# A change to a kernel

A Trainium2 kernel in Tile. Each change is traced through the code before it is run; then its result is given, and at the end why.

## The inputs

From the reference program:

~~~python
D_MODEL = 1024
BATCH = 1
SEQ = 1024
DEPTH = 1
CTX_LEN = 256
GRID_W = 64
W_LRU = 1024
LRU_HEADS = 16
LRU_HEAD_DIM = W_LRU // LRU_HEADS
CONV_W = 4
LRU_C = 8.0
W_FFT = 512
FFT_GROUPS = 4
FFT_GROUP_DIM = W_FFT // FFT_GROUPS
W_POOL = 512
POOL_WINDOWS = (2, 4, 8, 16)
POOL_GROUPS = len(POOL_WINDOWS)
POOL_GROUP_DIM = W_POOL // POOL_GROUPS
N_BRANCH = 3
IN_COLS = 2 * W_LRU + 2 * W_FFT + 2 * W_POOL + N_BRANCH * D_MODEL
SPLIT_POINTS = tuple(int(v) for v in np.cumsum([W_LRU, W_LRU, W_FFT, W_FFT, W_POOL, W_POOL]))
RMS_EPS = 1e-6
POS_BASE = 10000.0
kernel_name = "hybrid_rglru_fourier_pool_dit"
_first_inputs = setup_inputs
_narrow_inputs = setup_inputs
~~~

The reference program's inputs, by name, type and shape:

~~~text
x: float32 [1, 1024, 1024]
c: float32 [1, 1024]
ctx: float32 [1, 256, 1024]
c_ctx: float32 [1024]
norm_g: float32 [1, 1024]
ada_w: float32 [1, 1024, 3072]
ada_b: float32 [1, 3072]
w_in: float32 [1, 1024, 7168]
conv_w: float32 [1, 4, 1024]
conv_b: float32 [1, 1024]
lru_wa: float32 [1, 2, 16, 64, 64]
lru_ba: float32 [1, 2, 1024]
lru_wx: float32 [1, 2, 16, 64, 64]
lru_bx: float32 [1, 2, 1024]
lru_lam: float32 [1, 2, 1024]
fft_w: float32 [1, 4, 128, 128]
pool_w: float32 [1, 4, 128, 128]
pool_scale: float32 [1, 512]
proj_a: float32 [1, 1024, 1024]
proj_b: float32 [1, 512, 1024]
proj_c: float32 [1, 512, 1024]
w_out: float32 [1, 1024, 1024]
final_g: float32 [1024]
~~~

## The kernel

This version passes the check below. Parts that the changes do not touch are left out, as marked.

~~~python
from contextlib import ExitStack
import concourse.bass as bass
import concourse.tile as tile
from concourse import mybir
from concourse._compat import with_exitstack
F32 = mybir.dt.float32
F32R = mybir.dt.float32r
AF = mybir.ActivationFunctionType
ALU = mybir.AluOpType
D = 1024
T = 1024
TC = 256
NK = 8
HALF = 512
EPS = 1e-6
WINS = (2, 4, 8, 16)
O_NG, O_AB, O_CW, O_CB, O_BA, O_BX, O_LAM, O_PS = 0, 8, 32, 64, 72, 88, 104, 120
N_SMALL = 124
B_ULRU, B_ZLRU, B_UF, B_ZF, B_UP, B_ZP, B_G = 0, 8, 16, 20, 24, 28, 32
@with_exitstack
def tile_hybrid_mixer(
# ... lines 22 to 42 left out
    k_col: bass.AP,
    out: bass.AP,
    dbg=None,
):
# ... lines 47 to 69 stand in the diff
        return pacc.tile([128, 1024], F32, tag="acc", name=name)
# ... lines 71 to 79 stand in the diff
    def f(t):
        return t.bitcast(F32)
    def act(o, i, func=AF.Identity, **kw):
        S.activation(out=o, in_=i, func=func, **kw)
    def tt(o, a, b, op):
        V.tensor_tensor(o, a, b, op=op)
    def stt(o, a, s, b, op0, op1, **kw):
        V.scalar_tensor_tensor(o, a, s, b, op0=op0, op1=op1, **kw)
    def dump(name, ap):
        if dbg is not None and name in dbg:
            SP.dma_start(out=dbg[name], in_=ap)
    def split(hi, lo, src, eng="act", low="dve"):
        if eng == "act":
            S.copy(hi, src)
        elif eng == "pool":
            G.tensor_scalar(hi, src, 1.0, 0.0, op0=ALU.mult, op1=ALU.add)
        else:
            V.tensor_copy(hi, src)
        (G if low == "pool" else V).tensor_tensor(lo, src, f(hi), op=ALU.subtract)
    class Weight:
# ... lines 100 to 107 left out
        def low(self, eng):
            eng.tensor_tensor(self.lo, self.raw, f(self.hi), op=ALU.subtract)
            self.raw = None
        def ready(self, eng="act", low="dve"):
            if self.raw is not None:
                self.mk()
                split(self.hi, self.lo, self.raw, eng, low)
                self.raw = None
            return self
    class Queue:
# ... lines 118 to 120 left out
        def load(self, n):
            while len(self.made) < min(n, len(self.items)):
                key, src, shape, two = self.items[len(self.made)]
                self.made.append((key, Weight(key, src, shape, two)))
        def start(self):
            self.load(self.AHEAD)
        def get(self, key):
            for k, w in self.made:
                if k == key:
                    return w
            raise KeyError(key)
        def take(self, key, eng="act", ahead=1, low="dve"):
            assert self.items[self.pos][0] == key, (key, self.items[self.pos][0])
            self.load(self.pos + 1 + max(self.AHEAD, ahead))
            w = self.made[self.pos][1].ready(eng, low)
            for n in range(ahead):
                if self.pos + 1 + n < len(self.made):
                    self.made[self.pos + 1 + n][1].ready(eng, low)
            self.made[self.pos] = (key, None)
            self.pos += 1
            return w
    def mm3(o, pairs, first=True, last=True):
        n = len(pairs)
        for i, (wh, wl, xh, xl) in enumerate(pairs):
            PE.matmul(out=o, lhsT=wl, rhs=xh, start=first and i == 0, stop=False)
            PE.matmul(out=o, lhsT=wh, rhs=xl, start=False, stop=False)
            PE.matmul(out=o, lhsT=wh, rhs=xh, start=False, stop=last and i == n - 1)
    sml = const.tile([128, N_SMALL], F32, name="sml")
# ... lines 149 to 157 left out
    c8 = sc[:, 48:64]
    c4 = sc[:, 64:80]
    tmp = [sc[:, 80 + 16 * i:96 + 16 * i] for i in range(4)]
    rss = sc[:, 144:160]
    ht = {}
    ch = [None] * 2
    cl = [None] * 2
    def hs(k, h):
        return ht[k, h][:, 0:HALF], ht[k, h][:, HALF:T]
    def proj_half(o, w, h, ks=range(NK), **kw):
        mm3(o[:, h * HALF:(h + 1) * HALF],
            [(w.hi[:, k, :], w.lo[:, k, :]) + hs(k, h) for k in ks], **kw)
# ... lines 170 to 172 left out
    def item(key):
# ... lines 174 to 178 left out
        if key[:-1] == "bd":
            return key, bdw[n], (128, 4, 128), True
        if key[:-1] == "pa":
            return key, pa[n], KK, False
# ... lines 183 to 190 stand in the diff
    with tc.manual_schedule():
        later = []
        def flush():
            todo = later[:]
            later.clear()
            for t in todo:
                t()
# ... lines 198 to 202 left out
        SP.dma_start(out=sml, in_=small)
        SP.dma_start(out=edge, in_=k_edge)
        SP.dma_start(out=pos, in_=k_pos)
        xt = [f4(f"x{k}") for k in range(NK)]
# ... lines 207 to 215 stand in the diff
        SP.dma_start(out=sb[0], in_=cc[0:1, :].to_broadcast([128, 1024]))
        load_ada(0)
        wt["u0"] = Weight("wu0", in_block(B_ULRU))
        load_ada(1)
        wt["z0"] = Weight("wz0", in_block(B_ZLRU))
        load_ada(2)
        wt["z1"] = Weight("wz1", in_block(B_ZLRU + 1))
        load_ada(3)
        SP.dma_start(out=sb[1], in_=cc[1:2, :].to_broadcast([128, 1024]))
        load_ada(4)
        cx = []
        def add_pos(k, h0=0, h1=2):
            n = HALF // 64
            v = xt[k][:, h0 * HALF:h1 * HALF].rearrange("p (r c) -> p r c", c=64)
            m = (h1 - h0) * n
            if k < 4:
                e = pos[:, k * 16 + h0 * n:k * 16 + h1 * n].unsqueeze(2).to_broadcast([128, m, 64])
# ... lines 233 to 241 stand in the diff
        def warm_up(n):
            for _ in range(n):
                PE.matmul(out=pre_ps[:, 0:512], lhsT=warm[:, 0:128], rhs=warm, start=True, stop=True)
        def rstd_part(vs, pss):
            for v, ps in zip(vs, pss):
                act(v, ps, AF.Ln, scale=1.0 / D, bias=eps)
            for v in vs:
                act(v, v, AF.Exp, scale=-0.5)
        def dot_v(t, v, dst):
# ... lines 251 to 264 left out
        def xr(k, sl, eng):
            eng.tensor_tensor(xt[k][:, sl], xt[k][:, sl], rstd[:, sl], op=ALU.mult)
        def h_hi(k):
            sc_, sh_ = gsc[0][:, k:k + 1], shc[0][:, k:k + 1]
            for h in range(2):
                act(hs(k, h)[0], xt[k][:, H[h]], bias=sh_, scale=sc_)
            for h in range(2):
                act(xt[k][:, H[h]], xt[k][:, H[h]], bias=sh_, scale=sc_)
        def h_lo(k, eng):
            for h in range(2):
                hi, lo = hs(k, h)
                eng.tensor_tensor(lo, xt[k][:, H[h]], f(hi), op=ALU.subtract)
        def wave(k, names):
            for n in range(3):
# ... lines 279 to 286 stand in the diff
        def ctx_dot(m, eng):
            k, is_sh = m // 2, m % 2
            eng(ada_t.pop(k if is_sh else 8 + k), 1, (shc if is_sh else gsc)[1][:, k:k + 1])
        lam = sml[:, O_LAM:O_LAM + 16]
        t0, t1, t2, t3 = tmp
# ... lines 292 to 310 left out
        ps = [sm("ss0"), sm("ss1")]
# ... lines 312 to 333 left out
        V.tensor_copy(wt["u0"].mk(), wt["u0"].raw)
# ... lines 335 to 344 left out
        fix(1, 0)
        xr(1, FULL, V)
        xr(2, FULL, G)
        wt["z1"].ready("pool", "pool")
# ... lines 349 to 355 stand in the diff
        mod(2)
        h_lo(1, V)
        wave(1, ("u0", "z0"))
        wave(0, ("z1",))
        wave(1, ("z1",))
        act(sb[1], sb[1], AF.Silu)
        load_ada(5)
        dots = list(range(16))
        for k in range(2, NK):
            if k + 4 < NK:
                load_ada(k + 4)
            if k == 4:
                for i in range(2):
                    cx.append(f4(f"cx{i}", (128, 4, TC)))
                    SP.dma_start(out=cx[i], in_=cT[i])
            new_h(k)
            h_hi(k)
            if k < NK - 1:
                mod(k + 1)
# ... lines 375 to 394 left out
        psc = sm("ssc")
        rc = rstd[:, 0:TC]
        sq = junkg[0]
        def ctx_square():
            for i in range(2):
                act(junkg[i], cx[i].rearrange("p k t -> p (k t)"), AF.Square)
            G.tensor_tensor(sq, sq, junkg[1], op=ALU.add)
            for n in (2 * TC, TC):
                G.tensor_tensor(sq[:, 0:n], sq[:, 0:n], sq[:, n:2 * n], op=ALU.add)
        def ctx_sum():
            PE.matmul(out=psc[:, 0:TC], lhsT=ones, rhs=sq[:, 0:TC], start=True, stop=True)
        def ctx_scale(k):
            fix(k, 1)
            v = cx[k // 4][:, k % 4, :]
            stt(v, v, gsc[1][:, k:k + 1], rc, ALU.mult, ALU.mult)
            act(ch[k // 4][:, k % 4, :], v, bias=shc[1][:, k:k + 1])
        def ctx_low(k):
            v = cx[k // 4][:, k % 4, :]
            stt(cl[k // 4][:, k % 4, :], v, shc[1][:, k:k + 1], f(ch[k // 4])[:, k % 4, :], ALU.add, ALU.subtract)
        A = {}
        def preload(func):
            act(rss[:, 0:1], eps, func)
        def U(j, eng="pool", low="dve"):
            w = wt[f"u{j}"] = queue.take(f"u{j}", eng, 2, low)
            pacc_t[f"u{j}"] = acc(f"u{j}")
            for h in range(2):
                proj_half(pacc_t[f"u{j}"], w, h)
        def C(j):
            w = wt.pop(f"u{j}")
            o = pacc_t[f"c{j}"] = sm(f"c{j}")
            mm3(o[:, 0:TC], [(w.hi[:, k, :], w.lo[:, k, :], ch[k // 4][:, k % 4, :], cl[k // 4][:, k % 4, :])
                             for k in range(NK)])
        def Z(j, eng="pool"):
            w = queue.take(f"z{j}", eng)
            pacc_t[f"z{j}"] = acc(f"z{j}")
# ... lines 430 to 566 stand in the diff
            stt(t, t, 1.0, sbg, ALU.mult, ALU.mult, accum_out=gtc[:, d:d + 1])
            tt(gtc[:, d:d + 1], gtc[:, d:d + 1], sml[:, O_AB + 16 + d:O_AB + 17 + d], ALU.add)
        ops = {}
# ... lines 570 to 581 stand in the diff
            tt(a, c, a, ALU.subtract)
            tt(c, c, b, ALU.subtract)
            tt(d, d, c, ALU.subtract)
        def op_split(kk, eng="dve", low="pool"):
            for nm, src in zip(("T3", "T1", "T2", "T4"), quarters.pop(kk)):
# ... lines 587 to 622 stand in the diff
            def prep(self, i):
                x11, x12 = (self.raw[0][:, sl] for sl in H)
                x21, x22 = (self.raw[1][:, sl] for sl in H)
                if i == 0:
# ... lines 627 to 635 left out
                elif i == 4:
                    src = x12
                    G.tensor_tensor(src, src, self.s, op=ALU.subtract)
                elif i == 5:
                    src = x21
# ... lines 641 to 650 stand in the diff
                     for kk in range(4)])
            def evac(self, i):
                ps = self.ps.pop(i)[:, 0:HALF]
                if i < 2:
                    t = self.t[i] = f2(f"c{self.n}_{i}")
# ... lines 656 to 703 stand in the diff
                V.tensor_copy(u[:, 512:513], ue[:, 256:257])
                keep(f"UF{g}", u)
            return [sums, differences, cosines, sines]
        def pool(g, u):
            w = WINS[g]
            hw = w // 2
            st = [u]
# ... lines 711 to 719 stand in the diff
                return go
            def tail():
                cur = st[-1]
                sf = p1.tile([128, 16], F32, tag="t1", name=f"sf{g}")
# ... lines 724 to 731 left out
                if hw > 1:
                    ro = 15 + sum(x // 2 - 1 for x in WINS[:g])
                    tt(q[:, T - hw + 1:T], sf[:, 1:hw], edge[:, ro:ro + hw - 1], ALU.mult)
                    tt(q[:, T - hw + 1:T], q[:, T - hw + 1:T], u[:, T - hw + 1:T], ALU.subtract)
# ... lines 736 to 750 stand in the diff
                pairs.append(Pair(len(pairs), *todo[len(pairs)]))
            return pairs[n]
        def prep_to(n):
            nonlocal done
# ... lines 755 to 784 stand in the diff
        def y_split(j):
            yh[j], yl[j] = r4(f"yh{j}"), r4(f"yl{j}")
            split(yh[j], yl[j], yf[j])
# ... lines 788 to 803 stand in the diff
                if i == 0:
                    queue2.start()
                if i == 3:
                    queue2.get("pa0").ready()
                for j in ((0,), (1, 2), (3,), (4,), (5,))[i - 2] if i > 1 else ():
                    y_split(j)
# ... lines 810 to 823 stand in the diff
                    mm3(o[:, H[h]], [(w.hi[:, k, :], w.lo[:, k, :], yh[k][:, H[h]], yl[k][:, H[h]]) for k in ks],
                        first=0 in ks, last=NK - 1 in ks)
            flush()
            tt(g, g, o, ALU.mult)
        tabs = {}
        TW = (774, 1024, 512)
        def load_tabs():
            off = 0
            for n, wd in enumerate(TW):
                lo = f4(f"tf{n}", (128, wd))
                SP.dma_start(out=lo, in_=k_tab[:, off:off + wd])
                tabs[n] = lo
                off += wd
# ... lines 837 to 843 stand in the diff
                n, sl = 0, slice(b * 258, (b + 1) * 258)
            elif cls < 3:
                n, sl = 1, slice((cls - 1) * 512 + b * 256, (cls - 1) * 512 + (b + 1) * 256)
            else:
                n, sl = 2, slice(b * 256, (b + 1) * 256)
# ... lines 849 to 855 left out
        def group_dft():
            cg, fw = pq["cg"], pq["fw"]
            pq["h"], pq["l"] = [], []
            for n in range(2):
                ps = sm(f"pq{n}")
                PE.matmul(out=ps, lhsT=cg[:, n * 128:(n + 1) * 128], rhs=fw, start=True, stop=True)
                hi, lo = r2(f"pqh{n}"), r2(f"pql{n}")
# ... lines 863 to 866 left out
        def load_fold(g):
            w = fetch(f"UF{g}", f4(f"fo{g}"))
            fh, fl = r4(f"fh{g}"), r4(f"fl{g}")
            ex = p1.tile([128, 2, 128], F32R, tag="t1", name=f"ex{g}")
# ... lines 871 to 875 left out
        def S1(g):
            fh, fl, ex = ff.pop(("f", g))
            o, o2 = acc(f"s1_{g}"), sm(f"s1e_{g}")
            for b in range(8):
                n = b // 4
                ph, pl = pq["h"][n][:, g * 128:(g + 1) * 128], pq["l"][n][:, g * 128:(g + 1) * 128]
                sl = slice(b * 128, (b + 1) * 128)
# ... lines 883 to 885 left out
            ah, al = r4(f"ah{g}"), r4(f"al{g}")
            split(ah, al, o)
            xe = p1.tile([128, 2, 128], F32R, tag="t1", name=f"xe{g}")
            split(xe[:, 0, :], xe[:, 1, :], o2[:, 0:128])
# ... lines 890 to 902 stand in the diff
                    prs.append((ah[:, sl], al[:, sl]) + table(cls, b))
                if cls == 0:
# ... lines 905 to 913 stand in the diff
            cv = c[:, 0:512].rearrange("p (k e) -> p k e", e=2)
            tt(cv, cv, sv, ALU.add)
            z = fetch(f"ZF{g}", f4(f"zf{g}"))
            tt(y[:, 0:512], y[:, 0:512], z[:, 0:512], ALU.mult)
# ... lines 918 to 920 left out
        def load_poolw():
            raw = f4("pwf", (128, 512))
# ... lines 923 to 925 left out
        def load_pool(g):
# ... lines 927 to 929 left out
        def MP(g):
            ph, pl = ff.pop(("p", g))
            o = acc(f"mp{g}")
            sl = slice(g * 128, (g + 1) * 128)
# ... lines 934 to 945 left out
        split_tabs()
        load_poolw()
        load_fold(0)
        def run(keys):
# ... lines 950 to 956 stand in the diff
                sl = slice(h * HALF, (h + 1) * HALF)
                mm3(o[:, sl], [(w.hi[:, g0 + g, :], w.lo[:, g0 + g, :], ys[g][0][:, sl],
                                ys[g][1][:, sl]) for g in range(4)])
# ... lines 960 to 964 left out
        def gate_row(h):
            ps = sm(f"gt{h}")
            PE.matmul(out=ps, lhsT=ones, rhs=diag[h].rearrange("p d c -> p (d c)"), start=True, stop=True)
            S.copy(gtb[:, H[h]], ps)
        ident = p1.tile([128, 128], F32, tag="t1", name="ident")
        SP.dma_start(out=ident, in_=k_mat[:, 128:256])
# ... lines 971 to 998 left out
            if d > 4:
                load_wo(d - 5)
        mh, ml = [None] * 8, [None] * 8
# ... lines 1002 to 1008 stand in the diff
            woh[k], wol[k] = r4(f"woh{k}"), r4(f"wol{k}")
            split(woh[k], wol[k], raw, "act", "pool")
        for d in range(8):
# ... lines 1012 to 1022 left out
            g2, m = gates.pop((2, d)), macc[d]
# ... lines 1024 to 1026 left out
        dump("m2", f(ml[7]))
        fgt = f4("fgt")
        SP.dma_start(out=fgt, in_=fg.to_broadcast([128, 1024]))
        colt = f2("colt")
# ... lines 1031 to 1037 stand in the diff
                SP.dma_start(out=er[r * 64:(r + 1) * 64, :],
                             in_=k_row[2 * i + r:2 * i + r + 1, :].to_broadcast([64, 512]))
            G.tensor_tensor(xp[i][:, 0:512], xp[i][:, 0:512], er, op=ALU.add)
            G.tensor_tensor(xp[i][:, 512:1024], xp[i][:, 512:1024], colt, op=ALU.add)
# ... lines 1042 to 1044 left out
        def WO(i, ks, first, last):
            if first:
                po[i] = acc(f"o{i}")
            for h in range(2):
                sl = slice(h * HALF, (h + 1) * HALF)
                mm3(po[i][:, sl], [(mh[k][:, i * 128:(i + 1) * 128], ml[k][:, i * 128:(i + 1) * 128],
                                    woh[k][:, sl], wol[k][:, sl]) for k in ks], first=first, last=last)
        def finish(i):
# ... lines 1053 to 1056 left out
            for h in range(2):
                sl = slice(h * HALF, (h + 1) * HALF)
# ... lines 1059 to 1064 left out
            for h in range(2):
                sl = slice(h * HALF, (h + 1) * HALF)
# ... lines 1067 to 1122 left out
    th = lambda k: 2 * np.pi * ((t * k[None, :]) % 1024) / 1024
    ke, ko = 2 * np.arange(256), 2 * np.arange(256) + 1
    ke0 = 2 * np.arange(258)
    ce = np.cos(th(ke0))
# ... lines 1127 to 1129 left out
    co, se, so = np.cos(th(ko)), np.sin(th(ke)), np.sin(th(ko))
# ... lines 1131 to 1144 left out
    bd = np.zeros((8, 128, 4, 128), np.float32)
# ... lines 1146 to 1171 left out
def kernel(**inputs):
# ... lines 1173 to 1176 left out
    for name, a in zip(_NAMES, _layout(inputs)):
        arrays[f"in_{name}"] = a
        args.append(nc.dram_tensor(f"in_{name}", a.shape, mybir.dt.from_np(a.dtype), kind="ExternalInput").ap())
    args.append(nc.dram_tensor("out", (T, D), F32, kind="ExternalOutput").ap())
# ... lines 1181 to 1184 left out
~~~

## The check

Each version is built for the chip and then run in the instruction-level simulator with its race detector on. The run must end, and the outputs must be finite and agree with the reference within bounds. A version can fail by a data race, a semaphore race, a deadlock, NaN or inf, wrong values, a read of memory that it has not written, or a refusal by the build. The simulator fills memory that was never written with NaN and refuses most reads of bytes that still belong to an earlier tile. Tile gives a tile its slot at its first write; tiles of one tag take their slots in the order in which the code first writes them, while other ready work may be reordered; a deadlock over slots is found when the kernel is built.

## Change 1, to the kernel above

~~~diff
--- before.py
+++ after.py
@@ -47,23 +47,18 @@
     nc = tc.nc
     V, S, G, PE, SP = nc.vector, nc.scalar, nc.gpsimd, nc.tensor, nc.sync
     const = ctx.enter_context(tc.tile_pool(name="const", bufs=1))
-    p4 = ctx.enter_context(tc.tile_pool(name="p4", bufs=37))
-    p5 = ctx.enter_context(tc.tile_pool(name="p5", bufs=9))
-    p2 = ctx.enter_context(tc.tile_pool(name="p2", bufs=4))
+    p4 = ctx.enter_context(tc.tile_pool(name="p4", bufs=44))
+    p2 = ctx.enter_context(tc.tile_pool(name="p2", bufs=12))
     p1 = ctx.enter_context(tc.tile_pool(name="p1", bufs=3))
-    pacc = ctx.enter_context(tc.tile_pool(name="pacc", bufs=3, space=bass.MemoryType.PSUM))
+    pacc = ctx.enter_context(tc.tile_pool(name="pacc", bufs=2, space=bass.MemoryType.PSUM))
     pd = ctx.enter_context(tc.tile_pool(name="pd", bufs=1, space=bass.MemoryType.DRAM))
-    psm = ctx.enter_context(tc.tile_pool(name="psm", bufs=2, space=bass.MemoryType.PSUM))
+    psm = ctx.enter_context(tc.tile_pool(name="psm", bufs=4, space=bass.MemoryType.PSUM))
     def f4(name, shape=(128, 1024)):
         return p4.tile(list(shape), F32, tag="t4", name=name)
-    def f5(name, n=1280):
-        return p5.tile([128, n], F32, tag="t5", name=name)
     def f2(name, shape=(128, 512)):
         return p2.tile(list(shape), F32, tag="t2", name=name)
     def r4(name, shape=(128, 1024)):
         return p4.tile(list(shape), F32R, tag="t4", name=name)
-    def r5(name, n=1280):
-        return p5.tile([128, n], F32R, tag="t5", name=name)
     def r2(name, shape=(128, 512)):
         return p2.tile(list(shape), F32R, tag="t2", name=name)
     def acc(name):
@@ -71,9 +66,10 @@
     def sm(name):
         return psm.tile([128, 512], F32, tag="sm", name=name)
     kept = {}
-    def keep(key, t):
-        d = kept[key] = pd.tile([128, 1024], F32, tag="k_" + key, name="k_" + key)
-        SP.dma_start(out=d, in_=t)
+    def keep(key, t, part=slice(0, 1024)):
+        if key not in kept:
+            kept[key] = pd.tile([128, 1024], F32, tag="k_" + key, name="k_" + key)
+        SP.dma_start(out=kept[key][:, part], in_=t)
     def fetch(key, t):
         SP.dma_start(out=t, in_=kept.pop(key))
         return t
@@ -183,8 +179,7 @@
         if key[:-1] == "pb":
             return key, pb[n], KK, False
         return key, pc[n], KK, False
-    seq = ("u1 z2 z3 bd0 z4 g0 bd1 u2 z5 bd2 u3 z6 bd3 u4 z7 bd4 u5 g1 bd5 u6 g2 bd6 u7 g3 bd7 g4 "
-           "g5").split()
+    seq = "u1 z2 z3 u2 u3 u4 u5 u6 u7".split()
     queue = Queue([item(k) for k in seq])
     seq = ("pa0 pa1 pa2 pa3 pa4 pa5 pa6 pa7 pb0 pb1 pb2 pb3 pc0 pc1 pc2 pc3").split()
     queue2 = Queue([item(k) for k in seq])
@@ -207,9 +202,9 @@
         ada_t = {}
         def load_ada(k):
             for n in (8 + k, k):
-                ada_t[n] = f5(f"ada{n}", 1024) if n in (12, 13, 14, 15) else f4(f"ada{n}")
+                ada_t[n] = f4(f"ada{n}")
                 SP.dma_start(out=ada_t[n], in_=ada[n])
-        sb = [f5("sb0", 1024), f5("sb1", 1024)]
+        sb = [f4("sb0"), f4("sb1")]
         wt = {}
         for k in range(NK):
             SP.dma_start(out=xt[k], in_=xT[k])
@@ -233,9 +228,9 @@
             else:
                 e = pos[:, 64 + (k - 4) * 64:64 + (k - 3) * 64].unsqueeze(1).to_broadcast([128, m, 64])
             V.tensor_tensor(v, v, e, op=ALU.add)
-        rstd = f5("rstd", 1024)
+        rstd = f4("rstd")
         junk = p2.tile([128, 1024], mybir.dt.bfloat16, tag="t2", name="junk")
-        junkg = [f5("junkg0", 1024), f5("junkg1", 1024)]
+        junkg = [f4("junkg0"), f4("junkg1")]
         pre_ps = acc("warm")
         H = [slice(0, HALF), slice(HALF, T)]
         FULL = slice(0, T)
@@ -279,8 +274,10 @@
                 for nm in names:
                     w, o = wt[nm], pacc_t[nm]
                     for h in range(2):
-                        PE.matmul(out=o[:, H[h]], lhsT=(w.lo if n == 1 else w.hi)[:, k, :], rhs=hs(k, h)[n // 2],
+                        PE.matmul(out=bank(o, h), lhsT=(w.lo if n == 1 else w.hi)[:, k, :], rhs=hs(k, h)[n // 2],
                                   start=k == 0 and n == 0, stop=k == NK - 1 and n == 2)
+        def bank(o, h):
+            return o[h] if isinstance(o, list) else o[:, H[h]]
         def new_h(k):
             for h in range(2):
                 ht[k, h] = r4(f"h{k}_{h}")
@@ -349,7 +346,7 @@
         for k in range(3, NK):
             xr(k, FULL, G)
         h_lo(0, V)
-        pacc_t = {"u0": acc("u0"), "z0": acc("z0"), "z1": acc("z1")}
+        pacc_t = {"u0": acc("u0"), "z0": acc("z0"), "z1": [sm("z1a"), sm("z1b")]}
         wave(0, ("u0", "z0"))
         new_h(1)
         h_hi(1)
@@ -430,137 +427,152 @@
             for h in range(2):
                 proj_half(pacc_t[f"z{j}"], w, h)
         def ZA(j):
-            A["sz", j] = f4(f"sz{j}")
-            act(A["sz", j], pacc_t.pop(f"z{j}"), AF.Silu)
-        def conv_center(j, o, ps, n):
-            act(o, ps[:, 0:n], bias=sml[:, O_CB + j:O_CB + j + 1], scale=sml[:, O_CW + 16 + j:O_CW + 17 + j])
-        def conv_taps(j, o, ps, n):
-            cw = lambda i: sml[:, O_CW + i * 8 + j:O_CW + i * 8 + j + 1]
-            stt(o[:, 2:n], ps[:, 0:n - 2], cw(0), o[:, 2:n], ALU.mult, ALU.add)
-            stt(o[:, 1:n], ps[:, 0:n - 1], cw(1), o[:, 1:n], ALU.mult, ALU.add)
-            stt(o[:, 0:n - 1], ps[:, 1:n], cw(3), o[:, 0:n - 1], ALU.mult, ALU.add)
-        def CVL0(j):
-            A["xc", j] = f5(f"xc{j}")
-            conv_center(j, A["xc", j][:, TC:], pacc_t[f"u{j}"], T)
-        def CVL1(j):
-            conv_taps(j, A["xc", j][:, TC:], pacc_t.pop(f"u{j}"), T)
-        def CVL(j):
-            CVL0(j)
-            CVL1(j)
+            z = f4(f"sz{j}")
+            o = pacc_t.pop(f"z{j}")
+            if isinstance(o, list):
+                for h in range(2):
+                    act(z[:, H[h]], o[h], AF.Silu)
+            else:
+                act(z, o, AF.Silu)
+            keep(f"z{j}", z)
+        def conv_center(j, o, u, n):
+            act(o, u[:, 0:n], bias=sml[:, O_CB + j:O_CB + j + 1], scale=sml[:, O_CW + 16 + j:O_CW + 17 + j])
+        def conv_tap(j, o, u, n, i):
+            cw = sml[:, O_CW + i * 8 + j:O_CW + i * 8 + j + 1]
+            if i < 2:
+                stt(o[:, 2 - i:n], u[:, 0:n - 2 + i], cw, o[:, 2 - i:n], ALU.mult, ALU.add)
+            else:
+                stt(o[:, 0:n - 1], u[:, 1:n], cw, o[:, 0:n - 1], ALU.mult, ALU.add)
+        def conv(j, u):
+            xc = A["xc", j] = f4(f"xc{j}")
+            def last():
+                conv_tap(j, xc, u, T, 3)
+                if j % 2:
+                    keep(f"xc{j}", A.pop(("xc", j)))
+            return [lambda: conv_center(j, xc, u, T), lambda: conv_tap(j, xc, u, T, 0),
+                    lambda: conv_tap(j, xc, u, T, 1), last]
+        xcc = [f4(f"xcc{i}") for i in range(2)]
+        kxcc = pd.tile([128, 2048], F32, tag="k_xcc", name="k_xcc")
         def CVC(j):
-            xc = A["xc", j]
-            ps = pacc_t.pop(f"c{j}")
-            conv_center(j, xc[:, 0:TC], ps, TC)
-            conv_taps(j, xc[:, 0:TC], ps, TC)
-            xh, xl = A["xh", j], A["xl", j] = r5(f"xh{j}"), r5(f"xl{j}")
-            split(xh, xl, xc, "dve")
-        def CV(j):
-            CVL(j)
-            CVC(j)
-        def BD(j):
-            w = queue.take(f"bd{j}", "pool")
-            xh, xl = A.pop(("xh", j)), A.pop(("xl", j))
-            small_ps = None
-            for m, (dr, kind) in enumerate(((0, "r"), (0, "i"), (1, "r"), (1, "i"))):
-                o = acc(f"bd{j}_{m}")
-                if m % 2 == 0:
-                    small_ps = sm(f"bdc{j}_{m}")
-                oc = small_ps[:, (m % 2) * TC:(m % 2 + 1) * TC]
-                for lo, hi, dst in ((TC, TC + HALF, o[:, 0:HALF]), (TC + HALF, TC + T, o[:, HALF:T]), (0, TC, oc)):
-                    mm3(dst, [(w.hi[:, m, :], w.lo[:, m, :], xh[:, lo:hi], xl[:, lo:hi])])
-                g = A[kind, j, dr] = f5(f"{kind}{j}_{dr}")
-                bcol = (O_BA if kind == "r" else O_BX) + dr * 8 + j
-                bias = sml[:, bcol:bcol + 1]
-                lat = g[:, TC:] if dr == 0 else g[:, 0:T]
-                cxt = g[:, 0:TC] if dr == 0 else g[:, T:]
-                act(lat, o, AF.Sigmoid, bias=bias)
-                act(cxt, oc, AF.Sigmoid, bias=bias)
-        def IX(j):
-            xc = A.pop(("xc", j))
-            i0, i1 = A["i", j, 0], A["i", j, 1]
-            G.tensor_tensor(i0, i0, xc, op=ALU.mult)
-            G.tensor_tensor(i1[:, 0:T], i1[:, 0:T], xc[:, TC:], op=ALU.mult)
-            G.tensor_tensor(i1[:, T:], i1[:, T:], xc[:, 0:TC], op=ALU.mult)
-        def EXP(j):
-            for dr in range(2):
-                a = A["a", j, dr] = f5(f"a{j}_{dr}")
-                r = A["r", j, dr]
-                act(a, r, AF.Exp, scale=c8[:, dr * 8 + j:dr * 8 + j + 1])
-                act(r, r, AF.Tanh, scale=c4[:, dr * 8 + j:dr * 8 + j + 1])
-        def SQ(j):
-            for dr in range(2):
-                r = A["r", j, dr]
+            o = xcc[j // 4][:, (j % 4) * TC:(j % 4 + 1) * TC]
+            u = pacc_t.pop(f"c{j}")
+            conv_center(j, o, u, TC)
+            for i in (0, 1, 3):
+                conv_tap(j, o, u, TC, i)
+            if j % 4 == 3:
+                SP.dma_start(out=kxcc[:, (j // 4) * T:(j // 4 + 1) * T], in_=xcc[j // 4])
+        GATES = ((0, "r"), (1, "r"), (0, "i"), (1, "i"))
+        def lru(j):
+            t = {}
+            def weight(dr, kind):
+                n = 2 * dr + (kind == "i")
+                return t["wh"][:, n, :], t["wl"][:, n, :]
+            def bias(dr, kind):
+                b = (O_BA if kind == "r" else O_BX) + dr * 8 + j
+                return sml[:, b:b + 1]
+            def col(v, dr):
+                return v[:, dr * 8 + j:dr * 8 + j + 1]
+            def load():
+                xc = t["xc"] = A.pop(("xc", j)) if j % 2 == 0 else fetch(f"xc{j}", f4(f"xc{j}"))
+                t["xcc"] = p1.tile([128, TC], F32, tag="t1", name=f"xcc{j}")
+                SP.dma_start(out=t["xcc"], in_=kxcc[:, j * TC:(j + 1) * TC])
+                t["wf"] = f2(f"bd{j}_f", (128, 4, 128))
+                SP.dma_start(out=t["wf"], in_=bdw[j])
+                t["xh"], t["xl"] = r4(f"xh{j}"), r4(f"xl{j}")
+                split(t["xh"], t["xl"], xc, "act", "pool")
+            def split_small():
+                x = t["xs"] = r2(f"xs{j}")
+                split(x[:, 0:TC], x[:, TC:], t["xcc"], "dve")
+                t["wh"], t["wl"] = r2(f"bd{j}_h", (128, 4, 128)), r2(f"bd{j}_l", (128, 4, 128))
+                split(t["wh"], t["wl"], t.pop("wf"), "act")
+            def gates_c():
+                o = t["oc"] = acc(f"bdc{j}")
+                x = t.pop("xs")
+                for n, (dr, kind) in enumerate(GATES):
+                    mm3(o[:, n * TC:(n + 1) * TC], [weight(dr, kind) + (x[:, 0:TC], x[:, TC:])])
+            def gate(dr, kind):
+                o = t["o", kind] = acc(f"bd{kind}{j}_{dr}")
+                for h in range(2):
+                    mm3(o[:, H[h]], [weight(dr, kind) + (t["xh"][:, H[h]], t["xl"][:, H[h]])])
+            def sigmoid(dr, kind):
+                g = t[kind] = f4(f"{kind}{j}_{dr}")
+                act(g, t.pop(("o", kind)), AF.Sigmoid, bias=bias(dr, kind))
+            def sigmoid_c():
+                g, o = t["gc"], t.pop("oc")
+                for n, (dr, kind) in enumerate(GATES):
+                    act(g[:, n * TC:(n + 1) * TC], o[:, n * TC:(n + 1) * TC], AF.Sigmoid, bias=bias(dr, kind))
+            def p2():
+                gates_c()
+                preload(AF.Sigmoid)
+            def p3():
+                t["gc"] = f4(f"gc{j}")
+                sigmoid_c()
+                gate(0, "r")
+            def p4():
+                sigmoid(0, "r")
+                gate(0, "i")
+            def p5():
+                sigmoid(0, "i")
+                i = t["gc"][:, 2 * TC:].rearrange("p (d t) -> p d t", d=2)
+                tt(i, i, t.pop("xcc").unsqueeze(1).to_broadcast([128, 2, TC]), ALU.mult)
+            def exp(dr):
+                a = t["a"] = f4(f"a{j}_{dr}")
+                r = t["r"]
+                act(a, r, AF.Exp, scale=col(c8, dr))
+                act(r, r, AF.Tanh, scale=col(c4, dr))
+                G.tensor_tensor(t["i"], t["i"], t["xc"], op=ALU.mult)
+            def p6():
+                a, r = f2(f"ac{j}"), t["gc"]
+                t["ac"] = a
+                for dr in range(2):
+                    sl = slice(dr * TC, (dr + 1) * TC)
+                    act(a[:, sl], r[:, sl], AF.Exp, scale=col(c8, dr))
+                    act(r[:, sl], r[:, sl], AF.Tanh, scale=col(c4, dr))
+                exp(0)
+            def p7():
+                r = t["gc"][:, 0:2 * TC]
                 act(r, r, AF.Sqrt)
-        def BB(j, dr):
-            a, r, i = A["a", j, dr], A["r", j, dr], A["i", j, dr]
-            stt(r, a, 1.0, r, ALU.add, ALU.mult)
-            tt(r, r, i, ALU.mult)
-        def SCAN(j, dr):
-            a, b, o = A.pop(("a", j, dr)), A.pop(("r", j, dr)), A["i", j, dr]
-            if dr:
-                a, b, o = a[:, ::-1], b[:, ::-1], o[:, ::-1]
-            V.tensor_tensor_scan(o, a, b, 0.0, op0=ALU.mult, op1=ALU.add)
-        def Y(j):
-            h = A.pop(("i", j, 0))[:, TC:]
-            y = A["y", j] = A.pop(("sz", j))
-            tt(h, h, A.pop(("i", j, 1))[:, 0:T], ALU.add)
-            tt(y, y, h, ALU.mult)
-            keep(f"y{j}", A.pop(("y", j)))
-        def gate_evac(b, d):
-            def e(o):
-                g = f4(f"g{b}_{d}")
-                act(g, o, AF.Sigmoid)
-                keep(f"g{b}_{d}", g)
-            return e
-        def P(key, evac, eng="act", low="dve"):
-            w = queue.take(key, eng, 1, low)
-            o = acc(key)
-            for h in range(2):
-                proj_half(o, w, h)
-            flush()
-            evac(o)
-        ctx_square()
-        ZA(0)
-        U(1, "pool", "pool")
-        ctx_sum()
-        ZA(1)
-        rstd_part([rc], [psc[:, 0:TC]])
-        CVL0(0)
-        ch[:] = [r4(f"ch{i}", (128, 4, TC)) for i in range(2)]
-        cl[:] = [r4(f"cl{i}", (128, 4, TC)) for i in range(2)]
-        while dots:
-            ctx_dot(dots.pop(0), dot_v)
-        for k in range(NK):
-            ctx_scale(k)
-            if k:
-                ctx_low(k - 1)
-        ctx_low(NK - 1)
-        Z(2)
-        CVL1(0)
-        C(0)
-        C(1)
-        ZA(2)
-        CVC(0)
-        CVL(1)
-        CVC(1)
-        Z(3)
-        preload(AF.Sigmoid)
-        BD(0)
-        EXP(0)
-        IX(0)
-        SQ(0)
-        ZA(3)
-        Z(4)
-        BB(0, 0)
-        SCAN(0, 0)
-        BB(0, 1)
-        SCAN(0, 1)
-        P("g0", gate_evac(0, 0), "pool", "pool")
-        Y(0)
-        BD(1)
+                act(t["r"], t["r"], AF.Sqrt)
+            def p8():
+                a, r, i = t["ac"], t["gc"][:, 0:2 * TC], t["gc"][:, 2 * TC:]
+                stt(r, a, 1.0, r, ALU.add, ALU.mult)
+                tt(r, r, i, ALU.mult)
+                V.tensor_tensor_scan(i[:, 0:TC], a[:, 0:TC], r[:, 0:TC], 0.0, op0=ALU.mult, op1=ALU.add)
+                V.tensor_tensor_scan(i[:, TC:][:, ::-1], a[:, TC:][:, ::-1], r[:, TC:][:, ::-1], 0.0,
+                                     op0=ALU.mult, op1=ALU.add)
+                t["s"] = i[:, TC - 1:TC], i[:, TC:TC + 1]
+            def bb(dr):
+                a, r, i = t["a"], t["r"], t["i"]
+                stt(r, a, 1.0, r, ALU.add, ALU.mult)
+                tt(r, r, i, ALU.mult)
+            def scan(dr):
+                a, b, o = t.pop("a"), t.pop("r"), t.pop("i")
+                t["h", dr] = o
+                if dr:
+                    a, b, o = a[:, ::-1], b[:, ::-1], o[:, ::-1]
+                V.tensor_tensor_scan(o, a, b, t["s"][dr], op0=ALU.mult, op1=ALU.add)
+            def p10():
+                scan(0)
+                gate(1, "r")
+                preload(AF.Sigmoid)
+            def p11():
+                sigmoid(1, "r")
+                gate(1, "i")
+            def p13():
+                exp(1)
+                t.pop("xc")
+                t["z"] = fetch(f"z{j}", f4(f"z{j}"))
+            def p17():
+                G.tensor_tensor(t["h", 0], t["h", 0], t["h", 1], op=ALU.add)
+            def p18():
+                y = t.pop("z")
+                tt(y, y, t["h", 0], ALU.mult)
+                keep(f"y{j}", y)
+            return [load, split_small, p2, p3, p4, p5, p6, p7, p8, lambda: bb(0), p10, p11, lambda: sigmoid(1, "i"), p13,
+                    lambda: act(t["r"], t["r"], AF.Sqrt), lambda: bb(1), lambda: scan(1), p17, p18]
         adg = {}
         def gate_load(d):
-            adg[d] = f5(f"adg{d}", 1024)
+            adg[d] = f4(f"adg{d}")
             SP.dma_start(out=adg[d], in_=ada[16 + d])
         def gate_dot(d):
             t = adg.pop(d)
@@ -570,12 +582,8 @@
         for kk in range(4):
             ops["Y11", kk], ops["Y21", kk], ops["Y22", kk] = hs(kk, 0), hs(kk + 4, 0), hs(kk + 4, 1)
         quarters = {}
-        def op_whole(kk):
-            t = [f4(f"qa{kk}"), f4(f"qb{kk}")]
-            q = quarters[kk] = [t[n // 2][:, H[n % 2]] for n in range(4)]
-            for o, (k, h) in zip(q, ((kk, 1), (kk, 0), (kk + 4, 1), (kk + 4, 0))):
-                hi, lo = hs(k, h)
-                G.tensor_tensor(o, f(hi), f(lo), op=ALU.add)
+        for kk in range(4):
+            quarters[kk] = xt[kk][:, H[1]], xt[kk][:, H[0]], xt[kk + 4][:, H[1]], xt[kk + 4][:, H[0]]
         def op_sums(kk):
             a, b, c, d = quarters[kk]
             tt(b, a, b, ALU.subtract)
@@ -587,36 +595,51 @@
                 t = r4(f"{nm}_{kk}")
                 ops[nm, kk] = t[:, 0:HALF], t[:, HALF:T]
                 split(t[:, 0:HALF], t[:, HALF:T], src, eng, low)
-        for j in range(2, 8):
-            EXP(j - 1)
-            IX(j - 1)
-            SQ(j - 1)
-            U(j)
-            if j > 5:
-                op_sums(j - 6)
-                op_split(j - 6)
-            BB(j - 1, 0)
-            SCAN(j - 1, 0)
+        def run_all(pieces):
+            for p in pieces:
+                p()
+        ctx_square()
+        ZA(0)
+        U(1, "pool", "pool")
+        ctx_sum()
+        ZA(1)
+        rstd_part([rc], [psc[:, 0:TC]])
+        cv0 = conv(0, pacc_t["u0"])
+        cv0[0]()
+        ch[:] = [r4(f"ch{i}", (128, 4, TC)) for i in range(2)]
+        cl[:] = [r4(f"cl{i}", (128, 4, TC)) for i in range(2)]
+        while dots:
+            ctx_dot(dots.pop(0), dot_v)
+        for k in range(NK):
+            ctx_scale(k)
+            if k:
+                ctx_low(k - 1)
+        ctx_low(NK - 1)
+        run_all(cv0[1:])
+        Z(2)
+        C(0)
+        C(1)
+        ZA(2)
+        run_all(conv(1, pacc_t["u1"]))
+        op_sums(0)
+        op_split(0, "act")
+        CVC(0)
+        CVC(1)
+        Z(3)
+        for j in range(2, NK):
+            if j < 5:
+                op_sums(j - 1)
+                op_split(j - 1, "act")
+            wt[f"u{j}"] = queue.take(f"u{j}", "act", 1)
             C(j)
-            CV(j)
-            if j < 6:
-                ZA(j + 2)
-            preload(AF.Sigmoid)
-            BB(j - 1, 1)
-            SCAN(j - 1, 1)
-            if j < 5:
-                Z(j + 3)
-            else:
-                P(f"g{j - 4}", gate_evac(0, j - 4), "pool")
-            Y(j - 1)
-            if j > 4:
-                op_whole(j - 5)
-            BD(j)
+            if j == 2:
+                ZA(3)
+            CVC(j)
         PROD = ("Y11", "T1", "Y21", "T2", "Y22", "T3", "T4")
         class Pair:
             def __init__(self, n, keys, func):
                 self.n, self.keys, self.func = n, keys, func
-                self.raw = [f4(k + "_f") if n else f5(k + "_f", 1024) for k in keys]
+                self.raw = [f4(k + "_f") for k in keys]
                 for t, k in zip(self.raw, keys):
                     SP.dma_start(out=t, in_=item(k)[1].rearrange("p k o -> p (k o)"))
                 self.w, self.ps, self.t = [None] * 7, {}, {}
@@ -641,10 +664,10 @@
                     G.tensor_tensor(src, x11, src, op=ALU.subtract)
                 else:
                     src = x22
-                w = self.w[i] = r5(f"w{self.n}_{i}", 1024)
+                w = self.w[i] = r4(f"w{self.n}_{i}")
                 split(w[:, 0:HALF], w[:, HALF:T], src)
             def product(self, i):
-                ps = self.ps[i] = (sm if i in (1, 4) else acc)(f"p{self.n}_{i}")
+                ps = self.ps[i] = sm(f"p{self.n}_{i}")
                 w, self.w[i] = self.w[i], None
                 mm3(ps[:, 0:HALF],
                     [(w[:, kk * 128:(kk + 1) * 128], w[:, HALF + kk * 128:HALF + (kk + 1) * 128]) + ops[PROD[i], kk]
@@ -656,48 +679,59 @@
                     S.copy(t, ps)
                     return
                 a, d = self.t[0], self.t[1]
+                whole = self.keys[0][0] in "uU"
                 if i == 2:
-                    self.out = [f4(self.keys[0]), f4(self.keys[1])]
-                    tt(self.out[0][:, H[0]], a, ps, ALU.add)
+                    if whole:
+                        self.out = [f4(k) for k in self.keys]
+                        self.part = lambda b, h: self.out[b][:, H[h]]
+                    else:
+                        self.part = lambda b, h: f2(f"{self.keys[b]}_{h}")
+                    o = self.part(0, 0)
+                    tt(o, a, ps, ALU.add)
+                    self.finish(0, 0, o)
                 elif i == 3:
                     tt(a, a, ps, ALU.add)
                     self.t[2] = f2(f"c{self.n}_2")
                     G.tensor_tensor(self.t[2], a, d, op=ALU.add)
                 elif i == 4:
-                    tt(self.out[0][:, H[1]], self.t[2], ps, ALU.add)
-                    self.finish(0)
+                    o = self.part(0, 1)
+                    tt(o, self.t[2], ps, ALU.add)
+                    self.finish(0, 1, o)
                 elif i == 5:
                     tt(a, a, ps, ALU.add)
-                    G.tensor_tensor(self.out[1][:, H[1]], a, d, op=ALU.add)
+                    o = self.part(1, 1)
+                    G.tensor_tensor(o, a, d, op=ALU.add)
+                    self.finish(1, 1, o)
                 else:
-                    tt(self.out[1][:, H[0]], a, ps, ALU.add)
-                    self.finish(1)
-            def finish(self, b):
-                o, key = self.out[b], self.keys[b]
-                if key[:2] == "UF":
-                    extra.extend(fold(int(key[2]), o))
-                elif key[:2] == "UP":
-                    extra.extend(pool(int(key[2]), o))
-                else:
-                    if self.func is not None:
-                        act(o, o, self.func)
-                    keep(key, o)
+                    o = self.part(1, 0)
+                    tt(o, a, ps, ALU.add)
+                    self.finish(1, 0, o)
+            def finish(self, b, h, o):
+                key = self.keys[b]
+                if key[0] in "uU":
+                    if b != h:
+                        return extra.extend({"u": conv, "UF": lambda g, u: fold(g, u),
+                                             "UP": lambda g, u: pool(g, u)}[key[:-1]](int(key[-1]), self.out[b]))
+                    return
+                if self.func is not None:
+                    act(o, o, self.func)
+                keep(key, o, H[h])
         extra = []
         def fold(g, u):
             t = []
             def sums():
-                t.append(f5(f"fold{g}"))
+                t.append(f4(f"fold{g}"))
                 ue = t[0][:, 0:513]
                 tt(ue[:, 1:512], u[:, 1:512], u[:, 1023:512:-1], ALU.add)
                 V.tensor_copy(ue[:, 0:513:512], u[:, 0:513:512])
             def differences():
-                tt(t[0][:, 641:1152], u[:, 1:512], u[:, 1023:512:-1], ALU.subtract)
+                tt(t[0][:, 513:1024], u[:, 1:512], u[:, 1023:512:-1], ALU.subtract)
             def cosines():
                 ue = t[0][:, 0:513]
                 tt(u[:, 0:256], ue[:, 0:256], ue[:, 512:256:-1], ALU.add)
                 tt(u[:, 256:512], ue[:, 0:256], ue[:, 512:256:-1], ALU.subtract)
             def sines():
-                ue, uo = t[0][:, 0:513], t[0][:, 640:1152]
+                ue, uo = t[0][:, 0:513], t[0][:, 512:1024]
                 tt(u[:, 513:768], uo[:, 1:256], uo[:, 511:256:-1], ALU.subtract)
                 tt(u[:, 769:1024], uo[:, 1:256], uo[:, 511:256:-1], ALU.add)
                 V.tensor_copy(u[:, 768:769], uo[:, 256:257])
@@ -711,9 +745,7 @@
             def double(n):
                 def go():
                     cur = st[-1]
-                    nx = f5(f"pd{g}_{n}") if len(st) % 2 else f4(f"pd{g}_{n}")
-                    if len(st) > 2:
-                        nx = st[-2]
+                    nx = st[-2] if len(st) > 2 else f4(f"pd{g}_{n}")
                     tt(nx[:, n:T], cur[:, n:T], cur[:, 0:T - n], ALU.add)
                     V.tensor_copy(nx[:, 0:n], cur[:, 0:n])
                     st.append(nx)
@@ -736,15 +768,13 @@
                 keep(f"UP{g}", q[:, 0:T])
             return [double(2 ** n) for n in range(g + 1)] + [tail]
         todo = []
-        for n in ("F0", "F2", "P0", "P2"):
-            a, b = n, n[0] + str(int(n[1]) + 1)
-            todo.append((("U" + a, "U" + b), None))
-            todo.append((("Z" + a, "Z" + b), AF.Silu))
-        for a, b in zip("g6 h0 h2 h4 h6 i0 i2 i4 i6".split(), "g7 h1 h3 h5 h7 i1 i3 i5 i7".split()):
-            todo.append(((a, b), AF.Sigmoid))
+        for k in ("g0 g2 z4 u2 g4 g6 z6 h0 u4 h2 h4 h6 ZF0 u6 ZF2 ZP0 ZP2 i0 i2 UF0 UF2 UP0 UP2 i4 i6").split():
+            func = {"g": AF.Sigmoid, "h": AF.Sigmoid, "i": AF.Sigmoid, "z": AF.Silu, "Z": AF.Silu}.get(k[0])
+            todo.append(((k, k[:-1] + str(int(k[-1]) + 1)), func))
         pairs = []
         steps = [(n, i) for n in range(len(todo)) for i in range(7)]
-        LOOK = 4
+        LOOK = 3
+        LRU0, LRUN = 2, 18
         done = 0
         def pair(n):
             while len(pairs) < min(len(todo), n + 1):
@@ -755,30 +785,15 @@
             while done < min(len(steps), n):
                 m, q = steps[done]
                 pair(m).prep(q)
-                if q == (3 if m > 6 else 5):
-                    pair(m + 1) if m + 1 < len(todo) else None
+                if q == 4 and m + 1 < len(todo):
+                    pair(m + 1)
                 done += 1
+        at = {}
+        for j in range(NK):
+            for n, p in enumerate(lru(j)):
+                at.setdefault(LRU0 + LRUN * j + n, []).append(p)
         pair(0)
-        op_sums(2)
-        op_split(2, "dve", "dve")
-        EXP(7)
-        IX(7)
-        SQ(7)
-        op_whole(3)
-        queue.get("g5").ready("dve")
-        P("g4", gate_evac(0, 4))
-        op_sums(3)
-        prep_to(1)
-        op_split(3, "dve", "pool")
-        BB(7, 0)
-        SCAN(7, 0)
         prep_to(LOOK)
-        BB(7, 1)
-        SCAN(7, 1)
-        P("g5", gate_evac(0, 5))
-        prep_to(4)
-        for k in range(4):
-            ht.pop((k, 1))
         yf, yh, yl = [None] * 8, [None] * 8, [None] * 8
         def y_load(j):
             yf[j] = fetch(f"y{j}", f4(f"yf{j}"))
@@ -788,16 +803,6 @@
         for st, (n, i) in enumerate(steps):
             prep_to(st + 1 + LOOK)
             pairs[n].product(i)
-            if st == 3:
-                Y(7)
-            if (n, i) == (7, 0):
-                sbg = f5("sbg", 1024)
-                SP.dma_start(out=sbg, in_=cc[0:1, :].to_broadcast([128, 1024]))
-                act(sbg, sbg, AF.Silu)
-            if i == 0 and 7 < n < 16:
-                gate_load(n - 8)
-            if i == 4 and 7 < n < 16:
-                gate_dot(n - 8)
             if n == len(todo) - 1:
                 for j in ((0, 1), (2, 3), (4, 5), (6, 7))[i] if i < 4 else ():
                     y_load(j)
@@ -810,14 +815,17 @@
             if st:
                 m, q = steps[st - 1]
                 pairs[m].evac(q)
+            for p in at.pop(st, ()):
+                p()
             if extra:
                 extra.pop(0)()
+        assert not extra and not at
         pairs[steps[-1][0]].evac(steps[-1][1])
         pairs.clear()
         macc = [None] * 8
         def PA(d):
             w = queue2.take(f"pa{d}")
-            g = macc[d] = fetch(f"g0_{d}" if d < 6 else f"g{d}", f4(f"m{d}"))
+            g = macc[d] = fetch(f"g{d}", f4(f"m{d}"))
             o = acc(f"pa{d}")
             for ks in [(k,) for k in range(NK)] if d == 0 else [range(NK)]:
                 for h in range(2):
@@ -837,7 +845,7 @@
         def split_tabs():
             for n, wd in enumerate(TW):
                 raw = tabs[n]
-                tabs[n] = (r5(f"th{n}", wd), r5(f"tl{n}", wd))
+                tabs[n] = (r4(f"th{n}", (128, wd)), r4(f"tl{n}", (128, wd)))
                 split(*tabs[n], raw)
         def table(cls, b):
             if cls == 0:
@@ -890,13 +898,13 @@
             ff["a", g] = (ah, al, xe)
         ysb, ysc = [None] * 4, [None] * 4
         def bsplit(y, name):
-            h, l = r5(name + "h", 1024), r4(name + "l")
+            h, l = r4(name + "h"), r4(name + "l")
             split(h, l, y)
             return h, l
         def S2(g):
             ah, al, xe = ff.pop(("a", g))
-            o, o2 = acc(f"s2_{g}"), sm(f"s2e_{g}")
-            for cls, dst in ((0, o2[:, 0:258]), (1, o[:, 512:768]), (2, o[:, 0:256]), (3, o[:, 256:512])):
+            ce, co, sv = sm(f"ce{g}"), sm(f"co{g}"), sm(f"sv{g}")
+            for cls, dst in ((0, ce[:, 0:258]), (1, co[:, 0:256]), (2, sv[:, 0:256]), (3, sv[:, 256:512])):
                 prs = []
                 for b in range(2):
                     sl = slice(cls * 256 + b * 128, cls * 256 + (b + 1) * 128)
@@ -905,9 +913,9 @@
                     prs.append((xe[:, 0, :], xe[:, 1, :]) + table(0, 2))
                 mm3(dst, prs)
             c = f4(f"cs{g}")
-            S.copy(c[:, 0:513:2], o2[:, 0:257])
-            S.copy(c[:, 1:512:2], o[:, 512:768])
-            sv = o[:, 0:512].rearrange("p (e k) -> p k e", e=2)
+            S.copy(c[:, 0:513:2], ce[:, 0:257])
+            S.copy(c[:, 1:512:2], co[:, 0:256])
+            sv = sv.rearrange("p (e k) -> p k e", e=2)
             y = f4(f"yb{g}")
             tt(y[:, 0:512].rearrange("p (k e) -> p k e", e=2), c[:, 0:512].rearrange("p (k e) -> p k e", e=2), sv,
                ALU.subtract)
@@ -950,7 +958,14 @@
             for key in keys.split():
                 kind, g = key[:-1], int(key[-1])
                 {"A": PA, "p": load_pool, "s1": S1, "s2": S2, "f": load_fold, "mp": MP}[kind](g)
+        sbg = f4("sbg")
+        SP.dma_start(out=sbg, in_=cc[0:1, :].to_broadcast([128, 1024]))
+        act(sbg, sbg, AF.Silu)
+        for d in range(NK):
+            gate_load(d)
         run("A1 s10 f1 A2 s20 s11 f2 A3 s21 s12 f3 A4 s22 s13 A5 s23 A6 A7")
+        for d in range(NK):
+            gate_dot(d)
         flush()
         def PB(w, ys, o, g0=0):
             for h in range(2):
@@ -1002,7 +1017,7 @@
         def msplit(d):
             m = macc[d]
             macc[d] = None
-            mh[d], ml[d] = r5(f"mh{d}", 1024) if d < 4 else r4(f"mh{d}"), r4(f"ml{d}")
+            mh[d], ml[d] = r4(f"mh{d}"), r4(f"ml{d}")
             split(mh[d], ml[d], m)
         def split_wo(k):
             raw = wol[k]
@@ -1031,7 +1046,7 @@
         SP.dma_start(out=colt, in_=k_col)
         xp = {}
         def load_res(i):
-            xp[i] = f5(f"xr{i}", 1024)
+            xp[i] = f4(f"xr{i}")
             er = f2(f"er{i}")
             SP.dma_start(out=xp[i], in_=xn[i * 128:(i + 1) * 128, :])
             for r in range(2):
~~~

### Trace

1. The diff in order.
- Pools: `p4` 37 to 44 buffers, `p5` removed, `p2` 4 to 12, `pacc` 3 to 2, `psm` 2 to 4. Every former f5/r5 tile goes to tag t4 or t2.
- `keep` takes a part. The queue is cut to "u1 z2 z3 u2..u7". Ada, `sb`, `rstd` and `junkg` move to t4. `z1` becomes two sm tiles, through `bank`.
- `ZA` keeps z in DRAM. Conv becomes pieces, context conv goes to `xcc`/`kxcc`, and the recurrence becomes 19 pieces of `lru`. Quarters become views of `xt`.
- Pairs: products go to sm, outputs to halves, new `todo`, `LOOK = 3`, schedule `at`.
- `gate_load`/`gate_dot` move out of the pair loop to both sides of `run(...)`. `PA` fetches `g{d}`. Tables, bsplit, msplit and residuals move to t4; `S2` uses three sm tiles.

2. Does the space fit? A t4 slot is 4096 B, t5 was 5120, t2 is 2048, t1 is 1024.
- Before: 37*4096 + 9*5120 + 4*2048 + 3*1024 = 151552 + 46080 + 8192 + 3072 = 208896.
- After: 44*4096 + 12*2048 + 3072 = 180224 + 24576 + 3072 = 207872.
- That is 1024 B less with const unchanged. PSUM is 2*2 + 4 = 8 banks, as 3*2 + 2 was. No refusal for space.

3. Early PSUM slots. acc tiles are warm, u0, z0, then u1 after `ZA(0)` has read z0. z2 comes after `run_all(cv0[1:])` is done with u0, and z3 after `ZA(2)` and conv 1. Two slots suffice in the printed lines. sm tiles are ss0, ss1, z1a, z1b, and ssc can reuse ss0. For z1, `start=k == 0 and n == 0` is once per half, each half in its own bank, so no group clears another's bits.

4. Are the quarters right? `h_hi` ends with `act(xt[k][:, H[h]], xt[k][:, H[h]], bias=sh_, scale=sc_)`, so xt holds h in fp32. The tuple (kk,1), (kk,0), (kk+4,1), (kk+4,0) matches the removed `op_whole`. Closed by `quarters[kk] = xt[kk][:, H[1]], ...`.

5. Split outputs. `finish` is called with (0,0), (0,1), (1,1), (1,0). For u and U keys, `if b != h` fires at (0,1) and (1,0), the second half of each block. Other keys store each half with `keep(key, o, H[h])`, and each pair's two halves fill 1024 columns before the fetch. Complete.

6. Are lru inputs made in time? Piece n of head j runs at step 2 + 18j + n.
- Heads 0 and 1 use conv results from before the loop. u2 is pair 3, steps 21..27; conv 2 runs at 26..29 and conv 3 at 30..33. Head 2 loads at 38, head 3 at 56.
- u4 is pair 8, steps 56..62; its convs end at 68 and head 4 loads at 74. u6 is pair 13, steps 91..97; its convs end at 103 and head 6 loads at 110.
- kxcc is stored at j = 3 and j = 7, before the loop. Head 7 ends at 128 + 18 = 146 of 175 steps. The last pool piece falls near 167, so `assert not extra and not at` holds.

7. Fold and scan. The fold tile is now 1024 wide: sums 0..512, differences 513..1023, and `uo = t[0][:, 512:1024]` is read from its index 1. Column 512 (ue's last) is not read as uo. The scan starts from `t["s"][dr]`, columns TC-1 (forward end) and TC (reversed end), each the final state of its direction. Both are [128,1] fp32 scalars in SBUF, legal on VectorE.

8. t4 slots in the pair loop. Resident operands: Y11, Y21, Y22 on 12 ht tiles, T1..T4 on 16, so 28.
- Raws are 2, or 4 after `q == 4`; w is 4; one lru head holds up to 7 (xc, xh, xl, gc, r, i, a).
- At step 29: 28 + 4 + 4 + 7, plus out0, out1 and xc2, is 46. Is that a jam? The excess is the two raw DMAs of pair 5. `product(29)` frees a w, and conv 2's last tap frees out0; neither needs those DMAs. At step 65 `xc5` is the 44th tile, once PE has run `product(65)` from its prepared w. Tight, yet it drains.

9. t4 slots in the tail. The new lines are `for d in range(NK): gate_load(d)`, then `run("A1 s10 f1 A2 s20 s11 f2 A3 s21 s12 f3 A4 s22 s13 A5 s23 A6 A7")`, then `gate_dot(d)`. Eight adg tiles and sbg are thus held across the whole run. Before, each adg was loaded at i = 0 and consumed at i = 4 of one pair, so at most one lived.

10. Count at s22, keeping only tiles still read later:
- yh and yl 16, since PA5..PA7 still read them;
- macc 0..4, 5;
- th/tl for three tables, 6;
- ah/al of g = 2, 2;
- fh/fl of g = 3, 2 (f3 precedes, s13 follows);
- bsplit results of g = 0 and 1, 4, which `PB` reads as `ys[g][0]`, `ys[g][1]` (their assignment is in left-out lines);
- pa5, readied one ahead by `take`, 2;
- sbg and adg0..7, 9.

That is 46 against 44 slots, before c, y, z and the new h, l of s22, and before the pool weights and raws of queue2. Without the 9 it is 37, plus 5 for s22, or 42, which the former 46 slots could hold.

11. Can it drain as in step 8? yh/yl are freed only after PA7's matmuls, behind s22, s13 and s23 on PE's in-order stream. The tables wait for s23, macc for the merge, the bsplit tiles for PB. adg and sbg are freed only by `stt(t, t, 1.0, sbg, ...)` in `gate_dot`, on VectorE. In code that follows every `tt(cv, cv, sv, ALU.add)` and `tt(g, g, o, ALU.mult)` of the run, which need the unplaced tiles. VectorE's queue is strict FIFO, and under `tc.manual_schedule()` the code order is taken as the issue order. The waiting first write therefore needs a slot whose release stands behind that write: a cycle.

12. Correction of scope: if the builder hoisted the ready `gate_dot` work, nine slots would come back and 42 plus pool weights would sit at the limit. The printed lines give no sign of hoisting inside a manual schedule.

13. Weighing. Values, operand legality, PSUM banks and space all close. The fault met is slot exhaustion of tag t4 in the tail, from nine tiles held over the run with two slots fewer in all. It would be found when the kernel is built. The uncertainty is in left-out allocations and in reordering. Forecast: a deadlock over slots.

Verdict before the run: it deadlocks (chance of passing: 27 in 100).

### Result

The version deadlocked.

~~~text
DeadlockException: Deadlock detected!
Tile h4_1_390 (needed by I-392, InstActivation from kernel.py::79) is waiting for a slot of tag 't4' of pool 'p4' (bufs=44); all of that tag's slots are held by ada0_112, ada10_122, ada11_128, ada12_133, ada13_313, ada14_317, ada15_351, ada1_118, ada2_124, ada3_130, ada4_135, ada5_315, ada6_319, ada7_353, ada8_110, ada9_116, cx0_385, cx1_387, h0_0_232, h0_1_233, h1_0_276, h1_1_277, h2_0_321, h2_1_322, h3_0_355, h3_1_356, h4_0_389, rstd_137, sb0_99, sb1_100, wu0_h_218, wu0_l_219, wz0_h_234, wz0_l_235, wz1_h_249, wz1_l_250, x0_91, x1_92, x2_93, x3_94, x4_95, x5_96, x6_97, x7_98.
If the tiles on a line above must be live at the same time, raise bufs= for their tag or give some of them another tag.
  line 1196, in kernel: with tile.TileContext(nc) as tc:
~~~

## Trying a fix

The message counts 44 held t4 slots: sixteen ada, nine h, eight x, six weight tiles, cx0, cx1, rstd, sb0, sb1. The ScalarE write I-392 of `h4_1` wants a 45th. The former split had the same count: twelve ada, ten h, eight x, six weights and two cx made 38 for 37 slots, so a release by a context dot likely came in time. The change gives `junkg` tag t4; neither tile is held, and a left-out dot likely writes it first. That write now queues behind `h4_1`. A repair must give `junkg` slots of its own; two 4096-byte ones cost four t2 slots. Later xh/xl, one table pair and mh0/mh1 can reuse them. Steps 9 to 11 show the same excess with `adg`, so each dot should follow its load.

~~~diff
--- before.py
+++ after.py
@@ -49,5 +49,6 @@
     const = ctx.enter_context(tc.tile_pool(name="const", bufs=1))
     p4 = ctx.enter_context(tc.tile_pool(name="p4", bufs=44))
-    p2 = ctx.enter_context(tc.tile_pool(name="p2", bufs=12))
+    p5 = ctx.enter_context(tc.tile_pool(name="p5", bufs=2))
+    p2 = ctx.enter_context(tc.tile_pool(name="p2", bufs=8))
     p1 = ctx.enter_context(tc.tile_pool(name="p1", bufs=3))
     pacc = ctx.enter_context(tc.tile_pool(name="pacc", bufs=2, space=bass.MemoryType.PSUM))
@@ -62,4 +63,8 @@
     def r2(name, shape=(128, 512)):
         return p2.tile(list(shape), F32R, tag="t2", name=name)
+    def f5(name, shape=(128, 1024)):
+        return p5.tile(list(shape), F32, tag="t5", name=name)
+    def r5(name, shape=(128, 1024)):
+        return p5.tile(list(shape), F32R, tag="t5", name=name)
     def acc(name):
         return pacc.tile([128, 1024], F32, tag="acc", name=name)
@@ -231,5 +236,5 @@
         rstd = f4("rstd")
         junk = p2.tile([128, 1024], mybir.dt.bfloat16, tag="t2", name="junk")
-        junkg = [f4("junkg0"), f4("junkg1")]
+        junkg = [f5("junkg0"), f5("junkg1")]
         pre_ps = acc("warm")
         H = [slice(0, HALF), slice(HALF, T)]
@@ -479,5 +484,5 @@
                 t["wf"] = f2(f"bd{j}_f", (128, 4, 128))
                 SP.dma_start(out=t["wf"], in_=bdw[j])
-                t["xh"], t["xl"] = r4(f"xh{j}"), r4(f"xl{j}")
+                t["xh"], t["xl"] = r5(f"xh{j}"), r5(f"xl{j}")
                 split(t["xh"], t["xl"], xc, "act", "pool")
             def split_small():
@@ -846,5 +851,6 @@
             for n, wd in enumerate(TW):
                 raw = tabs[n]
-                tabs[n] = (r4(f"th{n}", (128, wd)), r4(f"tl{n}", (128, wd)))
+                mk = r4 if n else r5
+                tabs[n] = (mk(f"th{n}", (128, wd)), mk(f"tl{n}", (128, wd)))
                 split(*tabs[n], raw)
         def table(cls, b):
@@ -964,7 +970,6 @@
         for d in range(NK):
             gate_load(d)
+            gate_dot(d)
         run("A1 s10 f1 A2 s20 s11 f2 A3 s21 s12 f3 A4 s22 s13 A5 s23 A6 A7")
-        for d in range(NK):
-            gate_dot(d)
         flush()
         def PB(w, ys, o, g0=0):
@@ -1018,5 +1023,5 @@
             m = macc[d]
             macc[d] = None
-            mh[d], ml[d] = r4(f"mh{d}"), r4(f"ml{d}")
+            mh[d], ml[d] = (r5 if d < 2 else r4)(f"mh{d}"), r4(f"ml{d}")
             split(mh[d], ml[d], m)
         def split_wo(k):
~~~

The dots can write `junkg` without waiting for `h4_1`, so an ada slot can come back. Space stays 207872 bytes: 46 slots of 4096, eight of 2048, three of 1024. Eight t2 slots are the new risk: a head needs up to four, a pair three, and left-out weight sums likely one. xh/xl leave t4, which eases the loop count of step 8. The xt views live longer than before, so another slot cycle in the early projections remains possible. Chance of passing: 50 in 100.

The patched version deadlocked.

~~~text
DeadlockException: Deadlock detected!
Tile h5_1_424 (needed by I-426, InstActivation from kernel.py::84) is waiting for a slot of tag 't4' of pool 'p4' (bufs=44); all of that tag's slots are held by ada10_125, ada11_131, ada12_136, ada13_316, ada14_320, ada15_354, ada1_121, ada2_127, ada3_133, ada4_138, ada5_318, ada6_322, ada7_356, ada9_119, cx0_388, cx1_390, h0_0_235, h0_1_236, h1_0_279, h1_1_280, h2_0_324, h2_1_325, h3_0_358, h3_1_359, h4_0_392, h4_1_393, h5_0_423, rstd_140, sb0_102, sb1_103, wu0_h_221, wu0_l_222, wz0_h_237, wz0_l_238, wz1_h_252, wz1_l_253, x0_94, x1_95, x2_96, x3_97, x4_98, x5_99, x6_100, x7_101.
If the tiles on a line above must be live at the same time, raise bufs= for their tag or give some of them another tag.
  line 1201, in kernel: with tile.TileContext(nc) as tc:
~~~

### A second try, on top of the first

The first fault is gone: `h4_1` has its slot, and ada0 and ada8 are no longer held. The patch fell short, since the same preamble jams one step later. The 44 holders are fourteen ada, eleven h, eight x, six weight tiles, cx0, cx1, rstd, sb0 and sb1. The ScalarE write of `h5_1` wants a 45th. The x tiles could formerly be released once their h was split; `quarters` now reads all eight until `op_sums` and `op_split`. Two more h tiles come with each k, so at k = 7 the h, x, cx, weight, rstd and sb tiles take at least 35, leaving room for at most nine ada. A repair must retire the ada tiles earlier: context dots below index k - 1 can run before `new_h(k)`, as their likely last earlier reader, `mod`, is already past.

~~~diff
--- before.py
+++ after.py
@@ -371,4 +371,6 @@
                     cx.append(f4(f"cx{i}", (128, 4, TC)))
                     SP.dma_start(out=cx[i], in_=cT[i])
+            while dots and dots[0] < 2 * (k - 1):
+                ctx_dot(dots.pop(0), dot_v)
             new_h(k)
             h_hi(k)
~~~

Before `h5_1` at least eight ada tiles are retired in code order, and before `h7_1` twelve, so at most four ada are still held there and the cycle closes. Each dot still runs once, from the same list. Risks are left-out lines that pop `dots` without a guard or need an ada tile later, the projections that follow with eight x tiles still held, and the eight t2 slots in the pair loop, which this run has not reached. Chance of passing: 48 in 100.

The patched version passed the check.

The run confirms that the patched kernel passes the check; it was not run on a chip. The patch cures the fault by retiring ada tiles earlier, and gives up four t2 slots. No run tested the `gate_dot` move, the xh/xl, table or mh hunks alone. The first try's "38 for 37" is false: x0 and x1 were dead after `h_lo(0, V)` and `h_lo(1, V)`, which leaves at most 36. Its t2 estimate of three for a pair is one short: when evac 4 writes an output half, `self.t[0]`, `self.t[1]` and `self.t[2]` are all live, which makes four. Its dot writing `junkg`, and `mod` as last reader in the second try, were guesses at left-out lines. The "must" of both tries is too strong, since an earlier release of x tiles could free slots as well. Where the second try says that "the cycle closes", it means that no slot cycle remains there.

## Why change 1 failed

The rule is the message's: a first write waits while every slot of its tag is held, and the build stops when no holder can be released before it. What decides the case is the new last reader of x, the lines `quarters[kk] = xt[kk][:, H[1]], ...`. The removed `op_whole` rebuilt h from `hs`, so an x tile could die after its `h_lo`. Now all of them live past the whole k loop, in which two h tiles more are written each time.

Before the change those early deaths and the separate p5 slots protected these lines. The first try took the earlier count to be over its slots and looked to `junkg`. Giving that tile its own slots moved the jam by one k, which shows that the order of first writes likely played a part, but it did not make up for the x tiles. Retiring ada tiles sooner did.

On a chip. The build stops while the instructions are being ordered, so no program exists and nothing reaches a chip.

The trace in hindsight. The deadlock was forecast rightly but from a wrong cause: steps 9 to 11 place it in the tail, while the build stopped in the opening k loop. Step 4 held the deciding line and tested values only, never how long x lives. Step 8 began the t4 count at the pair loop. Step 13, "The fault met is slot exhaustion of tag t4 in the tail", is false as to the place. The tail jam itself was never reached: steps 10 to 12 rest partly on left-out lines and a guess about hoisting, and the patched version sets each `gate_dot` right after its `gate_load`, so its pass does not test them. The messages confirm exhaustion of t4 but not the tail count.

To carry over. When a change reads an old tile in place of a rebuilt copy, or merges or shrinks slot pools, recount the live tiles of that tag from the tile's first write to its new last reader, starting in the opening phase.
